# A change to a kernel

A Trainium2 kernel in raw Bass. Each change is traced through the code before it is run; then its result is given, and at the end why.

## The inputs

From the reference program:

~~~python
D_MODEL = 1024
BATCH = 1
SEQ = 512
DEPTH = 2
N_MIXERS = 4
DN_ALPHA = (2.0 * DEPTH) ** 0.25
DN_BETA = (8.0 * DEPTH) ** -0.25
LN_EPS = 1e-5
GDN_HEADS = 8
GDN_DK = D_MODEL // GDN_HEADS
GDN_DV = D_MODEL // GDN_HEADS
GDN_CONV = 4
GDN_CHUNK = 64
RET_HEADS = 4
RET_DK = D_MODEL // RET_HEADS
RET_DV = 2 * D_MODEL // RET_HEADS
RET_CHUNK = 128
RET_ROPE_BASE = 10000.0
GMLP_CHUNK = 128
GMLP_WIDTH = 2 * D_MODEL
GMLP_GROUPS = 8
SB_HEADS = 16
SB_DH = D_MODEL // SB_HEADS
SB_BLOCK = 128
FFN_HIDDEN = ((8 * D_MODEL // 3 + 255) // 256) * 256
FFN_CONV = 3
F32 = jnp.float32
DEPTH_2 = 1
HG_HEADS = 4
HG_HD = 128
HG_WIDTH = HG_HEADS * HG_HD
HG_CHUNK = 64
NSA_HEADS = 8
NSA_KV_HEADS = 2
NSA_HD = 64
NSA_GROUP = NSA_HEADS // NSA_KV_HEADS
NSA_WIDTH = NSA_HEADS * NSA_HD
NSA_KV_WIDTH = NSA_KV_HEADS * NSA_HD
N_BRANCH = 3
CMP_BLOCK = 32
CMP_STRIDE = 16
CMP_HIDDEN = 256
SLC_BLOCK = 64
SLC_TOPK = 16
SLC_Q_CHUNK = 64
WIN = 512
WIN_Q_BLOCK = 128
ROPE_DIM = NSA_HD // 4
def setup_inputs(seed=0):
    out = dict(first_inputs(seed))
    for name, value in second_inputs(seed + 1).items():
        if name != "x":
            out[name + "_2"] = value
    return out
def setup_inputs(seed=0):
    import zlib
    import numpy as np
    out = dict(_drawn_inputs(seed))
    spreads = {}
    factors = {'cond_b': 8.0,
     'ada_b': 4.429,
     'ffn_conv_b': 8.0,
     'gdn_norm_w': 8.0,
     'norm1_g_2': 6.833,
     'hg_norm_g_2': 22.073,
     'q_norm_g_2': 93.804,
     'k_norm_g_2': 30.593,
     'pe_cmp_2': 200.0,
     'norm2_g_2': 20.198,
     'conv_b_2': 20.775}
    for name, (base, spread) in spreads.items():
        noise = np.random.default_rng([zlib.crc32(name.encode()), seed]).standard_normal(out[name].shape)
        drawn = base * np.exp(spread * noise) if base else spread * noise
        out[name] = __import__('jax').numpy.asarray(drawn.astype(out[name].dtype))
    for name, factor in factors.items():
        out[name] = (out[name] * factor).astype(out[name].dtype)
    return out
~~~

## The kernel

This version passes the check below. Parts that the changes do not touch are left out, as marked.

~~~python
from contextlib import ExitStack
import numpy as np
import concourse.bass as bass
from concourse import mybir
ACT = mybir.ActivationFunctionType
ALU = mybir.AluOpType
F32 = mybir.dt.float32
I32 = mybir.dt.int32
AX = mybir.AxisListType.X
P = 128
D = 1024
T = 512
KC = D // P
# ... lines 14 to 23 left out
NH, NG, ND = 8, 2, 64
CB, CS = 32, 16
NCMP = (T - CB) // CS + 1
# ... lines 27 to 33 left out
        self.n, self.plan, self.engine = 0, plan, engine
    def tick(self, *name):
        self.n += 1
        if name:
            self.plan[(self.engine, *name)] = self.n
        return 1
# ... lines 40 to 72 left out
def program(nc, dr, out, plan):
    loads = load_order()
    load_at = {key: n for n, key in enumerate(loads)}
    with ExitStack() as ctx:
# ... lines 77 to 80 left out
        B = [ctx.enter_context(nc.psum_tensor(f"bank{i}", [P, 512], F32)) for i in range(8)]
        B4 = [b[:, :].rearrange("p (i c) -> p i c", c=P) for b in B]
        pe_done, act_done, dve_done, pool_done = (sem(n) for n in ("pe_done", "act_done", "dve_done", "pool_done"))
# ... lines 84 to 93 left out
        PE, AC, DV, PO = (Steps(plan, e) for e in ("pe", "act", "dve", "pool"))
        DONE = {"pe": pe_done, "act": act_done, "dve": dve_done, "pool": pool_done}
        def at(*name):
            return plan.get(name, 1)
# ... lines 98 to 101 left out
        ident = sb("ident", [P, P])
# ... lines 103 to 113 left out
        gvec = sb("gvec", [P, 16])
# ... lines 115 to 120 left out
        def region(offset, *shape):
            size = int(np.prod(shape))
            v = arena[:, offset:offset + size]
            if len(shape) == 2:
                v = v.rearrange("p (a b) -> p a b", b=shape[1])
            if len(shape) == 3:
                v = v.rearrange("p (a b c) -> p a b c", b=shape[1], c=shape[2])
            return v
# ... lines 129 to 195 left out
        before, bias1 = small[:, 56:64], small[:, 48:56]
# ... lines 197 to 232 left out
        def act_first(act):
            act.wait_ge(vectors_in, 16 * N_VECTORS)
            nc.scalar.activation(evec[:, 1, :], cvec[:, 2, :], ACT.Silu).then_inc(act_done, AC.tick())
            for n in range(2):
                act.wait_ge(pe_done, at("pe", "cond", "rows", n))
                nc.scalar.activation(first_rows[n], B[n][:, :], ACT.Copy).then_inc(act_done, AC.tick("cond", "rows", n))
            act.wait_ge(dve_done, at("dve", "condition"))
            wide = before.rearrange("p (k o) -> p k o", o=1).to_broadcast([P, KC, 32])
            nc.scalar.activation(e32, wide, ACT.Silu).then_inc(act_done, AC.tick("e32"))
            nc.scalar.activation(evec[:, 0, :], before, ACT.Silu).then_inc(act_done, AC.tick("conditions"))
            for name, dst in (("wab", wab), ("gvec", gvec), ("sel", sel[0:GH]), ("gconv", gconv), ("ones", ones)):
                load(name, dst, gdn_in)
            for m in range(4):
                act.wait_ge(pe_done, at("pe", "first", "rows", m))
                nc.scalar.activation(first_rows[2 + m], B[4 + m][:, :], ACT.Copy).then_inc(act_done, AC.tick("first", "rows", m))
# ... lines 248 to 289 left out
        def dve_ada(dve, i, l, k0=0, k1=KC):
# ... lines 291 to 305 left out
            for k in range(k0, k1):
                if k == 0:
                    ins = nc.vector.tensor_scalar(acc, w[:, :, 0, :], evec[:, e, 0:1], None, ALU.mult)
                else:
                    dve.wait_ge(dve_done, ada_step[0])
                    ins = nc.vector.scalar_tensor_tensor(out=acc, in0=w[:, :, k, :], scalar=evec[:, e, k:k + 1], in1=acc,
# ... lines 312 to 331 left out
        def gdn_ahead(pe, s0, s1):
            for s in range(s0, min(s1, 7 * AHEAD_OUT)):
                n, k = s // 7, s % 7
                if k == 0:
                    if n >= 2:
                        pe.wait_ge(dve_done, at("dve", "gdn_out", "ahead", n - 2))
# ... lines 338 to 344 left out
                if k == 6:
                    ins.then_inc(pe_done, PE.tick("gdn_out", "ahead", n))
        def dve_ahead(dve, tag, i, n, bank):
            g = mod1 if i < 2 else mod
            dve.wait_ge(pe_done, at("pe", tag, "ahead", n))
            nc.vector.scalar_tensor_tensor(out=XT[:, n, :], in0=B[bank][:, :], scalar=g[:, i, 16 + n:17 + n], in1=XT[:, n, :],
                                           op0=ALU.mult, op1=ALU.add).then_inc(dve_done, DV.tick(tag, "ahead", n))
        def pe_gdn_out(pe):
# ... lines 353 to 355 left out
            for n in (4, 5):
                pe.wait_ge(dve_done, at("dve", tag, "ahead", n - 2))
# ... lines 358 to 540 left out
        def act_down(act, i, has_squares=True):
# ... lines 542 to 548 left out
            for p in range(KC // 2):
# ... lines 550 to 557 left out
                nc.scalar.activation(up_m1[0], B[p % 2][:, 0:TH], ACT.Copy).then_inc(act_done, AC.tick(tag, "m1", p))
                act.wait_ge(pe_done, at("pe", tag, "M7", p))
                nc.scalar.activation(up_m7, B[4 + p % 2][:, 0:TH], ACT.Copy).then_inc(act_done, AC.tick(tag, "m7", p))
# ... lines 561 to 589 left out
        def dve_down(dve, i, gate, mi, has_mean, has_squares=True):
# ... lines 591 to 593 left out
            def add(n, half, src, gated, name=None):
# ... lines 595 to 598 left out
                ins = nc.vector.scalar_tensor_tensor(out=x, in0=src, scalar=g[:, mi, gate + n:gate + n + 1], in1=x, op0=ALU.mult, op1=ALU.add)
# ... lines 600 to 703 left out
        def dve_layer_norm(dve, tag, stats, which, i, sc, sh, scaled):
# ... lines 705 to 724 left out
            for m, part in enumerate(parts):
# ... lines 726 to 730 left out
                nc.vector.tensor_tensor(x, x, wide(rstd, part), ALU.mult).then_inc(dve_done, DV.tick(tag, "normed", c, n0))
# ... lines 732 to 736 left out
        def dve_whole_norm(dve, tag):
# ... lines 738 to 741 left out
            for n in range(KC):
                nc.vector.tensor_tensor(XT[:, n, :], XT[:, n, :], B[2][:, :], ALU.subtract).then_inc(dve_done, DV.tick())
                if n == 3:
                    dve.wait_ge(act_done, at("act", tag, "rstd"))
                    dve.wait_ge(dve_done, DV.n)
                    for m in range(4):
                        nc.vector.tensor_tensor(XT[:, m, :], XT[:, m, :], rstd, ALU.mult).then_inc(dve_done, DV.tick(tag, "normed", m))
                if n > 3:
                    dve.wait_ge(dve_done, DV.n)
                    nc.vector.tensor_tensor(XT[:, n, :], XT[:, n, :], rstd, ALU.mult).then_inc(dve_done, DV.tick(tag, "normed", n))
# ... lines 752 to 754 left out
        def act_rsqrt(act, out_, src, eps):
            nc.scalar.activation(out_, src, ACT.Ln, bias=gvec[:, eps:eps + 1]).then_inc(act_done, AC.tick())
            act.wait_ge(act_done, AC.n)
            return nc.scalar.activation(out_, out_, ACT.Exp, scale=-0.5)
        def act_layer_norm(act, tag, stats, hooks):
# ... lines 760 to 767 left out
            for c, cols in enumerate(HALVES):
                for n in range(KC):
                    act.wait_ge(dve_done, at("dve", tag, "normed", c, n))
# ... lines 771 to 775 left out
        def act_square_norm(act, tag, stats):
# ... lines 777 to 782 left out
            for n in range(KC):
                act.wait_ge(dve_done, at("dve", tag, "normed", n))
# ... lines 785 to 789 left out
        def pool_layer_norm(pool, tag, after="modulated"):
# ... lines 791 to 797 left out
        def act_rms(act, tag, stats, hooks=None):
            begin(None, None, tag)
            if hooks is None:
                act.wait_ge(pe_done, at("pe", stats, "sums", KC - 1))
                act_rsqrt(act, rstd, B[3][:, :], 5).then_inc(act_done, AC.tick(tag, "rstd"))
                for n in range(KC):
                    act.wait_ge(dve_done, at("dve", tag, "normed", n))
                    nc.scalar.activation(HT[:, n, :], HT[:, n, :], ACT.Identity, bias=comb_v[:, 1, n:n + 1])\
                        .then_inc(act_done, AC.tick(tag, "modulated", n))
            else:
# ... lines 808 to 811 left out
                for c, cols in enumerate(HALVES):
                    for n in range(KC):
                        act.wait_ge(dve_done, at("dve", tag, "normed", c, n))
# ... lines 815 to 819 left out
        def dve_rms(dve, tag, which, sc, sh, affine=None):
            begin(None, None, tag)
            dve_combine(dve, which, 2, sc, sh, None)
            if affine is not None:
                dve.wait_ge(act_done, at("act", tag, "rstd"))
                dve.wait_ge(dve_done, DV.n)
                for n in range(KC):
                    dve.wait_ge(pool_done, at("pool", affine, "affine", n))
                    nc.vector.scalar_tensor_tensor(out=HT[:, n, :], in0=XT[:, n, :], scalar=comb_v[:, 0, n:n + 1], in1=rstd,
                                                   op0=ALU.mult, op1=ALU.mult).then_inc(dve_done, DV.tick(tag, "normed", n))
            else:
                dve.wait_ge(dve_done, DV.n)
                for c, cols in enumerate(HALVES):
                    dve.wait_ge(act_done, at("act", tag, "rstd", c))
                    for n in range(KC):
                        nc.vector.scalar_tensor_tensor(out=HT[:, n, cols], in0=XT[:, n, cols], scalar=comb_v[:, 0, n:n + 1], in1=rstd[:, cols],
                                                       op0=ALU.mult, op1=ALU.mult).then_inc(dve_done, DV.tick(tag, "normed", c, n))
# ... lines 837 to 880 left out
        def dve_up(dve, i):
# ... lines 882 to 899 left out
            def taps(j, out_, src, half, name):
                dve.wait_ge(act_done, at("act", tag, name, j))
                for m in range(1, 3):
# ... lines 903 to 906 left out
                    last.then_inc(dve_done, DV.tick(tag, "conv" if half == 0 else "conv_u", j))
# ... lines 908 to 915 left out
            def ada(j, half):
                first_blocks = {1: (0, 0, 2), 2: (0, 2, 5), 3: (0, 5, 8), 7: (1, 0, 4), 8: (1, 4, 8)}
                step = 2 * j + half - 1
# ... lines 919 to 959 left out
        def act_keep_m1(act, i, j):
# ... lines 961 to 964 left out
            nc.scalar.activation(up_kept(j), up_bank(j)[:, 0:TH], ACT.Copy).then_inc(act_done, AC.tick(tag, "m1", j))
# ... lines 966 to 968 left out
        def act_up(act, i):
# ... lines 970 to 982 left out
            def keep_m7(j):
# ... lines 984 to 986 left out
                nc.scalar.activation(up_m7, B[2 + j % 2][:, 0:TH], ACT.Copy).then_inc(act_done, AC.tick(tag, "m7", j))
            for j in range(FC + 1):
# ... lines 989 to 996 left out
                if j:
                    act.wait_ge(dve_done, at("dve", tag, "conv", j - 1))
                    nc.scalar.activation(ffn_y[:, (j - 1) % 2, :], ffn_y[:, (j - 1) % 2, :], ACT.Silu).then_inc(act_done, AC.tick(tag, "gate", j - 1))
# ... lines 1000 to 1041 left out
        def pe_gdn(pe):
# ... lines 1043 to 1099 left out
            def vtok(h):
# ... lines 1101 to 1104 left out
                pe.wait_ge(act_done, at("act", "gdn", "silu", h, 2))
# ... lines 1106 to 1122 left out
            for h in range(GH):
# ... lines 1124 to 1129 left out
                def ahead(n0, n1):
                    if h + 2 < GH:
                        pe_dense4(pe, ("gdn", h + 2), n0, n1)
                    elif h + 1 == GH:
                        gdn_ahead(pe, 24 + n0, 24 + n1)
# ... lines 1135 to 1185 left out
                nc.tensor.matmul(B[5][:, 0:P], G["kd4"][:, 0, :], G["U4"][:, 0, :], start=True, stop=True).then_inc(pe_done, PE.tick("gdn", "kv", h, 0))
# ... lines 1187 to 1190 left out
                for i in range(1, NT):
# ... lines 1192 to 1199 left out
                    if i < NT - 1:
                        nc.tensor.matmul(B[5][:, 0:P], G["kd4"][:, i, :], gdn_vn[:, i % 2, :], start=True, stop=True)\
                            .then_inc(pe_done, PE.tick("gdn", "kv", h, i))
# ... lines 1203 to 1212 left out
        def act_gdn(act):
# ... lines 1214 to 1218 left out
            nc.scalar.activation(S1[0:GH, :], B[3][0:GH, :], ACT.Abs, bias=gvec[0:GH, 2:3]).then_inc(act_done, AC.tick())
            nc.scalar.activation(S2[0:GH, :], B[3][0:GH, :], ACT.Relu, bias=gvec[0:GH, 2:3]).then_inc(act_done, AC.tick())
# ... lines 1221 to 1223 left out
            nc.scalar.activation(small[0:GH, 40:41], gvec[0:GH, 1:2], ACT.Exp).then_inc(act_done, AC.tick())
# ... lines 1225 to 1247 left out
            def silu(h, u):
# ... lines 1249 to 1253 left out
                nc.scalar.activation(G[("qs", "ks", "vs")[u]], G[("cq", "ck", "cv")[u]], ACT.Silu).then_inc(act_done, AC.tick("gdn", "silu", h, u))
            def square(h, u):
                act.wait_ge(act_done, at("act", "gdn", "silu", h, u))
# ... lines 1257 to 1259 left out
            def roots(h):
# ... lines 1261 to 1264 left out
                nc.scalar.activation(G["r2"], B[2][:, :], ACT.Ln, bias=gvec[:, 5:6]).then_inc(act_done, AC.tick())
# ... lines 1266 to 1271 left out
            def gate(h):
# ... lines 1273 to 1275 left out
                nc.scalar.activation(G["zs"], B[1][:, :], ACT.Silu).then_inc(act_done, AC.tick("gdn", "z", h))
            def lower(h):
                act.wait_ge(pe_done, at("pe", "gdn", "LT", h))
                nc.scalar.activation(G["LT"], B[4][:, :], ACT.Copy).then_inc(act_done, AC.tick("gdn", "LT", h))
            def oroot(h):
# ... lines 1281 to 1284 left out
                nc.scalar.activation(G["ro"], B[3][:, :], ACT.Ln, bias=gvec[:, 5:6]).then_inc(act_done, AC.tick("gdn", "oln", h))
# ... lines 1286 to 1299 left out
            for h in range(GH):
# ... lines 1301 to 1318 left out
                nc.scalar.activation(G["U"], B[2][:, :], ACT.Copy).then_inc(act_done, AC.tick("gdn", "U", h))
                act.wait_ge(pe_done, at("pe", "gdn", "W", h))
                nc.scalar.activation(G["W"], B[3][:, :], ACT.Copy).then_inc(act_done, AC.tick("gdn", "W", h))
# ... lines 1322 to 1326 left out
                nc.scalar.activation(OT_g[:, h, :], B[3][:, :], ACT.Copy, scale=gvec[:, 0:1]).then_inc(act_done, AC.tick("gdn", "oc", h))
# ... lines 1328 to 1331 left out
        def dve_conv4(dve, h, u, j0=0, j1=4):
            out_, src = G[("cq", "ck", "cv")[u]], B[u % 2]
            if j0 == 0:
                dve.wait_ge(pe_done, at("pe", "gdn", "proj", h, u))
                if h:
                    dve.wait_ge(act_done, at("act", "gdn", "silu", h - 1, u))
            for j in range(j0, j1):
# ... lines 1339 to 1341 left out
                else:
                    dve.wait_ge(dve_done, conv_step[0])
                    ins = nc.vector.scalar_tensor_tensor(out=out_[:, j:], in0=src[:, 0:T - j], scalar=tap, in1=out_[:, j:],
# ... lines 1345 to 1347 left out
        def dve_gdn(dve):
# ... lines 1349 to 1416 left out
            def normed(h):
                dve.wait_ge(act_done, at("act", "gdn", "ro", h))
                dve.wait_ge(dve_done, at("dve", "gdn", "gated", h))
                nc.vector.tensor_tensor(OT_g[:, h, :], OT_g[:, h, :], G["ro"], ALU.mult).then_inc(dve_done, DV.tick("gdn", "out", h))
# ... lines 1421 to 1428 left out
            for h in range(GH):
# ... lines 1430 to 1481 left out
                for i in range(NT):
# ... lines 1483 to 1488 left out
                    if i < NT - 1:
                        dve.wait_ge(pe_done, at("pe", "gdn", "kv", h, i))
# ... lines 1491 to 1632 left out
        def act_keep_out(act, name, p):
            act.wait_ge(pe_done, at("pe", "ret_out", name, p))
            if name == "M1":
                if p == 0:
                    act.wait_ge(dve_done, at("dve", "ret", "c", "g", RH - 1, 1))
                nc.scalar.activation(out_m1[p], out_banks[p][0][:, 0:TH], ACT.Copy).then_inc(act_done, AC.tick("ret_out", "m1", p))
            else:
                if p >= 2:
                    act.wait_ge(dve_done, at("dve", "ret_out", "bt", p - 2))
                nc.scalar.activation(out_m7[p % 2], out_banks[p][1][:, 0:TH], ACT.Copy).then_inc(act_done, AC.tick("ret_out", "m7", p))
# ... lines 1643 to 1768 left out
        def pe_ret(pe):
# ... lines 1770 to 1788 left out
            def first_products(kind, h):
# ... lines 1790 to 1796 left out
                for a in range(2):
                    if kind == "v" and h:
                        if a == 0:
                            pe.wait_ge(dve_done, at("dve", "ret", "centred", h - 1, 3))
                        else:
                            pe.wait_ge(act_done, at("act", "ret", "std", h - 1))
# ... lines 1803 to 1879 left out
        def dve_ret(dve):
# ... lines 1881 to 1946 left out
            def scaled(h):
                dve.wait_ge(act_done, at("act", "ret", "std", h))
# ... lines 1949 to 2020 left out
            dve.wait_ge(act_done, at("act", "ret", "std", RH - 1))
# ... lines 2022 to 2038 left out
        def act_keep_ret(act, name, kind, h, a, before):
# ... lines 2040 to 2043 left out
            nc.scalar.activation(dst, src, ACT.Copy).then_inc(act_done, AC.tick("ret", name.lower(), kind, h, a))
        def ret_hooks(act):
            return {(0, 5): lambda: act_keep_ret(act, "M1", "qk", 0, 0, None), (0, 7): lambda: act_keep_ret(act, "M1", "qk", 0, 1, None)}
        def act_ret(act):
# ... lines 2048 to 2059 left out
            def root(h):
                act_root_tables()
                act.wait_ge(pe_done, at("pe", "ret", "var", h))
                act_rsqrt(act, R["rs"], B[5 - 4 * (h % 2)][:, :], 5).then_inc(act_done, AC.tick("ret", "std", h))
            keep("M7", "qk", 0, None)
            for h in range(RH):
# ... lines 2066 to 2071 left out
                for a in range(2):
                    act.wait_ge(pe_done, at("pe", "ret", "M2", "v", h, a))
                    nc.scalar.activation(ret_V[:, a, 0:TH], B[Y + a][:, 0:TH], ACT.Copy).then_inc(act_done, AC.tick("ret", "v", h, a))
# ... lines 2075 to 2077 left out
                for u in range(4):
# ... lines 2079 to 2081 left out
                    nc.scalar.activation(ret_G[:, u, :], B[Y + u][:, :], ACT.Silu).then_inc(act_done, AC.tick("ret", "gate", h, u))
                for c in range(4):
                    act.wait_ge(pe_done, at("pe", "ret", "o", h, c))
                    nc.scalar.activation(OT_r[:, 4 * h + c, :], B[X + c][:, :], ACT.Copy).then_inc(act_done, AC.tick("ret", "o", h, c))
# ... lines 2086 to 2102 left out
        NX = region(o, 8, T); o += 8 * T
        HI = region(o, NT, T); o += NT * T
        VSW = region(o, NT, 280); o += NT * 280
        COSF = region(o, T); o += T
        SINF = region(o, T); o += T
# ... lines 2108 to 2167 left out
        def act_mix_front(act, units_out):
# ... lines 2169 to 2171 left out
            nc.scalar.activation(SINF, angle[1], ACT.Sin).then_inc(act_done, AC.tick())
            nc.scalar.activation(COSF, angle[2], ACT.Sin).then_inc(act_done, AC.tick())
# ... lines 2174 to 2184 left out
        def dve_mix_front(dve):
            def step(ins):
                ins.then_inc(dve_done, DV.tick())
                dve.wait_ge(dve_done, DV.n)
# ... lines 2189 to 2222 left out
        def halves(v, l):
# ... lines 2224 to 2227 left out
        def pe_hg(pe):
# ... lines 2229 to 2231 left out
            for h in range(HH):
# ... lines 2233 to 2256 left out
                for i in range(NT):
# ... lines 2258 to 2260 left out
                    if i < NT - 1:
                        if i:
                            pe.wait_ge(dve_done, at("dve", "hg", "S", h, i - 1))
                        nc.tensor.matmul(B[5][:, 0:P], tiles(hgb["KD"])[:, i, :], hv, start=True, stop=True)\
                            .then_inc(pe_done, PE.tick("hg", "kv", h, i))
# ... lines 2266 to 2274 left out
        def dve_hg(dve):
# ... lines 2276 to 2283 left out
            for h in range(HH):
                q, k = QH[:, h, :], KH[:, h, :]
                def diff(h, t):
# ... lines 2287 to 2293 left out
                    if kind == "diag":
                        b8 = b.rearrange("p (n e) -> p n e", e=8)
                        ins = nc.vector.tensor_tensor(d.rearrange("p (n e) -> p n e", e=8), b8, b8[:, :, x:x + 1].to_broadcast([P, T // 8, 8]),
                                                      ALU.subtract)
                    elif kind == "level":
# ... lines 2299 to 2303 left out
                        ins = nc.vector.tensor_tensor(dup, up, ref, ALU.subtract)
                    elif kind == "qe":
                        ins = nc.vector.tensor_copy(d, b)
                    else:
                        b4 = tiles(b)
                        ins = nc.vector.tensor_tensor(tiles(d), b4[:, :, P - 1:P].to_broadcast([P, NT, P]), b4, ALU.subtract)
# ... lines 2310 to 2322 left out
                for t, (kind, x) in enumerate(TASKS):
# ... lines 2324 to 2332 left out
                    if kind == "diag":
                        if t >= 3:
                            dve.wait_ge(pe_done, at("pe", "hg", "task", h, t - 3))
                        ins = nc.vector.scalar_tensor_tensor(out=HP[t % 3], in0=d, scalar=1.0, in1=q, op0=ALU.min, op1=ALU.mult)
                    elif kind == "level":
                        if x > 3:
                            dve.wait_ge(pe_done, at("pe", "hg", "task", h, t - 1))
                        ins = nc.vector.tensor_tensor(halves(hgb["QL"], x)[1], halves(d, x)[1], halves(q, x)[1], ALU.mult)
                    elif kind == "qe":
                        dve.wait_ge(pool_done, at("pool", "hg", "k", h, t - 1))
                        ins = nc.vector.tensor_tensor(hgb["QE"], d, q, ALU.mult)
                    else:
                        ins = nc.vector.tensor_tensor(HP[t % 3], d, k, ALU.mult)
# ... lines 2346 to 2361 left out
                for i in range(NT - 1):
                    dve.wait_ge(pe_done, at("pe", "hg", "kv", h, i))
                    if i == 0:
                        ins = nc.vector.tensor_copy(hgS[:, 0, :], B[5][:, 0:P])
                    else:
                        dve.wait_ge(dve_done, DV.n)
                        ins = nc.vector.scalar_tensor_tensor(out=hgS[:, i % 2, :], in0=hgS[:, (i - 1) % 2, :], scalar=small[:, 16 + i:17 + i],
# ... lines 2369 to 2372 left out
        def pool_hg(pool):
            begin(pool, "pool", "mix")
            pool.wait_ge(dve_done, at("dve", "hg", "zeros"))
            for h in range(HH):
                k = KH[:, h, :]
                for t, (kind, x) in enumerate(TASKS[:12]):
                    pool.wait_ge(dve_done, at("dve", "hg", "q", h, t))
                    if kind == "diag":
                        p8 = HP[t % 3].rearrange("p (n e) -> p n e", e=8)
                        k8 = k.rearrange("p (n e) -> p n e", e=8)
                        ins = nc.gpsimd.tensor_tensor(p8, p8, k8[:, :, x:x + 1].to_broadcast([P, T // 8, 8]), ALU.mult)
                    else:
                        ins = nc.gpsimd.tensor_tensor(halves(hgb["KL"], x)[0], halves(HD[t % 3], x)[0], halves(k, x)[0], ALU.mult)
                    ins.then_inc(pool_done, PO.tick("hg", "k", h, t))
            PO.mark("end", "mix")
        def act_hg(act):
# ... lines 2389 to 2398 left out
            for h in range(HH):
# ... lines 2400 to 2408 left out
                nc.scalar.activation(hgb["KD"], B[3][:, :], ACT.Copy).then_inc(act_done, AC.tick("hg", "kd", h))
# ... lines 2410 to 2416 left out
                act_units(act, units_out, units_done(h, HG_SLOTS - 1))
                act_root_tables()
                act.wait_ge(pe_done, at("pe", "hg", "oss", h))
                act_rsqrt(act, hgb["AT"], B[5][:, :], 5).then_inc(act_done, AC.tick("hg", "ostd", h))
            act.wait_ge(act_done, AC.n)
            nc.scalar.activation(VSW[:, :, 256:280], VSW[:, :, 256:280], ACT.Sigmoid).then_inc(act_done, AC.tick())
            AC.mark("end", "mix")
        sqn = [region(work + m * T, T) for m in range(2)]
        rsn = [region(work + 2 * T, T), region(work + 3 * T, T)]
        tan = region(work + 4 * T, T)
        XP = region(0, 2, CB, 2 * NCMP)
        o = 4 * CB * NCMP
        SIL = region(o, 2, 256); o += 512
        HID = region(o, 4, 2 * NCMP); o += 8 * NCMP
        assert o <= 4 * HH * T
        o = work
        Pn = [region(o + m * 2 * T, 2 * NT, P) for m in range(3)]; o += 6 * T
        PTn = [region(o + m * 2 * T, 2, T) for m in range(2)]; o += 4 * T
        tri = region(o, T); o += T
        KCMP = region(o, 32); o += 32
        VCMP = region(o, 2, ND); o += 2 * ND
        assert o <= 26000
        SB = ((0, 1), (6, 7))
        NORMED = [4, 0, 1, 2, 3, 6, 7]
# ... lines 2441 to 2448 stand in the diff
            def ahead(n, k0=0, k1=4):
                if n >= 2 and k0 == 0:
                    pe.wait_ge(dve_done, at("dve", "mix_out", "ahead", n - 2))
                ins = out_steps(pe, "mix_out", n, MIX_BANK[n], lambda c: GH_[:, c, :], k0, k1, k0 == 0, k1 == 4)
                if k1 == 4:
                    ins.then_inc(pe_done, PE.tick("mix_out", "ahead", n))
                    if n == KC - 1:
                        used(("mix_out", 0))
            begin(None, None, "nsa")
            pe.wait_ge(act_done, at("act", "mix", "unit", len(UNITS) - 1))
            pe.wait_ge(dve_done, at("dve", "hg", "out", HH - 2))
            ahead(0, 0, 3)
            ahead(1, 0, 3)
            begin(pe, "pe", "nsa")
            def ss(n):
                pe.wait_ge(act_done, at("act", "nsa", "sq", n))
                nc.tensor.matmul(B[n % 2][:, :], headsum[:, :], sqn[n % 2], start=True, stop=True).then_inc(pe_done, PE.tick("nsa", "ss", n))
            def compress(s0, s1):
                for s in range(s0, min(s1, 2 * CB)):
                    kv, l = 1 - s // CB, s % CB
                    if l == 0:
# ... lines 2470 to 2513 stand in the diff
                    for i in range(NT):
                        for g in range(NG):
                            last = nc.tensor.matmul(B4[SB[n % 2][g]][:, i, 0:NCMP], NX[half(g), r, i * P:(i + 1) * P], KCMP[half(g), 0:NCMP],
                                                    start=True, stop=True)
                else:
                    for g in range(NG):
                        last = nc.tensor.matmul(B[SB[n % 2][g]][:, 0:(i + 1) * P], NX[half(g), r, i * P:(i + 1) * P],
                                                NX[half(g), 5 + b, 0:(i + 1) * P], start=True, stop=True)
                last.then_inc(pe_done, PE.tick("nsa", "score", n))
            def values(n):
                r, b, i = ITEMS[n]
                pe.wait_ge(act_done, at("act", "nsa", "pt", n, 1))
                if b == 0:
                    if r:
                        pe.wait_ge(dve_done, at("dve", "nsa", "o", r - 1))
                    for g in range(NG):
                        last = nc.tensor.matmul(B[4 + g][half(g), :], VCMP[0:NCMP, g, :], PTn[n % 2][0:NCMP, g, :], start=True, stop=True)
                else:
                    for j in range(i + 1):
                        for g in range(NG):
                            last = nc.tensor.matmul(B[4 + g][half(g), i * P:(i + 1) * P], VSW[:, j, (b - 1) * P + g * ND:(b - 1) * P + (g + 1) * ND],
                                                    PTn[n % 2][:, g, j * P:(j + 1) * P], start=False, stop=True, skip_group_check=True)
# ... lines 2536 to 2546 stand in the diff
                        if b == 0:
                            last = nc.tensor.transpose(B4[2 + g][0:NCMP, j, :], Pn[n % 3][:, 4 * g + j, 0:NCMP], ident[:, :])
                        else:
                            last = nc.tensor.transpose(B4[2 + g][:, j, :], Pn[n % 3][:, 4 * g + j, :], ident[:, :])
                    last.then_inc(pe_done, PE.tick("nsa", "pt", n, g))
                if n:
                    values(n - 1)
            values(len(ITEMS) - 1)
            PE.mark("end", "nsa")
        def act_nsa(act):
            begin(act, "act", "nsa")
            act_root_tables()
            for n, c in enumerate(NORMED):
                if n >= 2:
                    act.wait_ge(pe_done, at("pe", "nsa", "ss", n - 2))
                nc.scalar.activation(sqn[n % 2], NX[:, c, :], ACT.Square).then_inc(act_done, AC.tick("nsa", "sq", n))
                act.wait_ge(pe_done, at("pe", "nsa", "ss", n))
                if n >= 2:
                    act.wait_ge(dve_done, at("dve", "nsa", "normed", n - 2))
# ... lines 2566 to 2577 stand in the diff
                if n >= 3:
                    act.wait_ge(pe_done, at("pe", "nsa", "pt", n - 3, 1))
                if b == 0:
                    for g in range(NG):
                        act.wait_ge(dve_done, at("dve", "nsa", "max", n, g))
                        nc.scalar.activation(Pn[n % 3][:, 4 * g:4 * g + 4, 0:NCMP], B4[SB[n % 2][g]][:, :, 0:NCMP], ACT.Exp, scale=SCALE)\
                            .then_inc(act_done, AC.tick("nsa", "exp", n, g))
                else:
                    for g in range(NG):
# ... lines 2587 to 2592 left out
            for n, (r, b, i) in enumerate(ITEMS):
# ... lines 2594 to 2597 left out
                for g in range(NG):
                    act.wait_ge(pe_done, at("pe", "nsa", "pt", n, g))
                    if b == 0:
                        ins = nc.scalar.activation(PTn[n % 2][0:NCMP, g, :], B[2 + g][0:NCMP, :], ACT.Copy)
                    else:
                        ins = nc.scalar.activation(PTn[n % 2][:, g, 0:(i + 1) * P], B[2 + g][:, 0:(i + 1) * P], ACT.Copy)
                    ins.then_inc(act_done, AC.tick("nsa", "pt", n, g))
            AC.mark("end", "nsa")
        def dve_nsa(dve):
            begin(dve, "dve", "nsa")
            def step(ins):
                ins.then_inc(dve_done, DV.tick())
                dve.wait_ge(dve_done, DV.n)
            def blocks_of(kv):
                for g in range(NG):
                    for a in range(2):
                        tok = NX[half(g), 4 + kv, a * CS:a * CS + NCMP * CS].rearrange("p (n l) -> p l n", l=CS)
                        dst = XP[half(g), kv, a * CS:(a + 1) * CS, g * NCMP:(g + 1) * NCMP]
                        pos = pecmp[half(g), kv, a * CS:(a + 1) * CS].rearrange("p (l o) -> p l o", o=1).to_broadcast([ND, CS, NCMP])
                        ins = nc.vector.tensor_tensor(dst, tok, pos, ALU.add)
                ins.then_inc(dve_done, DV.tick("nsa", "blocks", kv))
            blocks_of(1)
            nc.vector.memset(tri[:, 0:3 * P], 0.0).then_inc(dve_done, DV.tick())
# ... lines 2621 to 2640 stand in the diff
                r, b, i = ITEMS[n]
                dve.wait_ge(pe_done, at("pe", "nsa", "score", n))
                if b == 0:
                    S = [B4[SB[n % 2][g]][:, :, 0:NCMP] for g in range(NG)]
                    m4 = [small[:, 24 + 4 * g:28 + 4 * g] for g in range(NG)]
                    for g in range(NG):
                        ins = nc.vector.tensor_tensor(S[g], S[g], cm, ALU.add)
                    step(ins)
                    for g in range(NG):
                        ins = nc.vector.reduce_max(m4[g], S[g], AX)
                    step(ins)
                    for g in range(NG):
                        nc.vector.tensor_tensor(S[g], S[g], m4[g].rearrange("p (i o) -> p i o", o=1).to_broadcast([P, NT, NCMP]), ALU.subtract)\
                            .then_inc(dve_done, DV.tick("nsa", "max", n, g))
                else:
                    for g in range(NG):
                        S, c = B[SB[n % 2][g]], 2 * (n % 2) + g
# ... lines 2658 to 2664 stand in the diff
                dve.wait_ge(act_done, at("act", "nsa", "exp", n, 1))
                if b == 0:
                    Pc = Pn[n % 3][:, :, 0:NCMP]
                    s8 = small[:, 32:40]
                    step(nc.vector.reduce_sum(s8, Pc, AX))
                    step(nc.vector.reciprocal(s8, s8))
                    for g in range(NG):
                        s4 = s8[:, 4 * g:4 * g + 4]
                        step(nc.vector.tensor_tensor(s4, s4, valid, ALU.mult))
                        step(nc.vector.tensor_tensor(s4, s4, VSW[:, :, 256 + 3 * (NG * 2 * g + r)], ALU.mult))
                        w4 = s4.rearrange("p (i o) -> p i o", o=1).to_broadcast([P, NT, NCMP])
                        nc.vector.tensor_tensor(Pc[:, 4 * g:4 * g + 4, :], Pc[:, 4 * g:4 * g + 4, :], w4, ALU.mult)\
                            .then_inc(dve_done, DV.tick("nsa", "p", n, g))
                else:
                    c = 40 + 2 * (n % 2)
                    step(nc.vector.reciprocal(small[:, c:c + 2], small[:, c:c + 2]))
# ... lines 2681 to 2689 left out
        def pool_nsa(pool):
            begin(pool, "pool", "nsa")
            for g in range(NG):
                other = (1 - g) * NCMP
                ins = nc.gpsimd.memset(XP[half(g), :, :, other:other + NCMP], 0.0)
            ins.then_inc(pool_done, PO.tick("nsa", "zeros"))
            PO.mark("end", "nsa")
        def dve_o(dve, r):
            last_item = max(n for n, item in enumerate(ITEMS) if item[0] == r)
            dve.wait_ge(pe_done, at("pe", "nsa", "pv", last_item))
            nc.vector.tensor_copy(HT[half(0), 4 + r, :], B[4][half(0), :])
            nc.vector.tensor_copy(HT[half(1), 4 + r, :], B[5][half(1), :]).then_inc(dve_done, DV.tick("nsa", "o", r))
        comb = sb("comb", [P, P + 8])
        headsum = sb("headsum", [P, P])
        rot = sb("rot", [P, P])
        w2c = sb("w2c", [P, 2, 2, ND])
# ... lines 2706 to 2708 left out
        def load(name, dst, landed):
            nc.scalar.dma_start(dst[tuple([slice(None)] * len(dst.shape))], dr[name]).then_inc(landed, 16)
# ... lines 2711 to 2866 left out
    last = np.arange(NCMP) * CS + CB - 1
# ... lines 2868 to 2908 left out
    for half in range(2):
# ... lines 2910 to 2957 left out
    nsa = w[512:].reshape(NG, 4, ND, D).transpose(1, 0, 2, 3).reshape(512, D)
# ... lines 2959 to 2977 left out
~~~

## The check

Each version is built for the chip and then run in the instruction-level simulator with its race detector on. The run must end, and the outputs must be finite and agree with the reference within bounds. A version can fail by a data race, a semaphore race, a deadlock, NaN or inf, wrong values, a read of memory that it has not written, or a refusal by the build. The simulator fills memory that was never written with NaN and refuses most reads of bytes that still belong to an earlier tile.

## Change 1, to the kernel above

~~~diff
--- before.py
+++ after.py
@@ -2441,8 +2441,9 @@
         GAIN = {0: 0, 1: 0, 2: 0, 3: 0, 4: 1, 6: 2, 7: 3}
         SCALE = ND ** -0.5
         ITEMS = [(r, b, i) for r in range(4) for b, i in [(0, 0)] + [(b, i) for b in (1, 2) for i in range(NT)]]
-        MIX_BANK = [6, 7, 6, 7, 6, 7, 6, 7]
-        MIX_AHEAD = {0: 2, 1: 3, 3: 4, 4: 5, 5: 6}
+        MIX_BANK = [6, 7, 6, 7, 6, 7, 6, 3]
+        MIX_AHEAD = {0: 2, 1: 3, 2: 4, 3: 5, 4: 6}
+        CMP_ROWS = (slice(0, 2 * NCMP), slice(ND, ND + 2 * NCMP))
         def half(g):
             return slice(ND * g, ND * g + ND)
         def pe_nsa(pe):
@@ -2470,44 +2471,49 @@
                         pe.wait_ge(dve_done, at("dve", "nsa", "blocks", kv))
                         pe.wait_ge(pool_done, at("pool", "nsa", "zeros"))
                     w = slot_of(pe, ("cmp", kv, l // 16)).rearrange("p (l n) -> p l n", n=256)
-                    last = nc.tensor.matmul(B[4 + kv][0:2 * NCMP, 0:256], XP[:, kv, l, :], w[:, l % 16, :], start=(l == 0), stop=(l == CB - 1))
+                    last = nc.tensor.matmul(B[4 + kv][CMP_ROWS[l % 2], 0:256], XP[:, kv, l, :], w[:, l % 16, :], start=(l < 2), stop=(l >= CB - 2))
                     if l % 16 == 15:
                         last.then_inc(pe_done, PE.tick("nsa", "cmp1", kv, l // 16))
                         used(("cmp", kv, l // 16))
             ss(0)
             ahead(0, 3, 4)
             ahead(1, 3, 4)
-            for n, c in enumerate(NORMED):
-                if n + 1 < len(NORMED):
-                    ss(n + 1)
-                compress(10 * n, 10 * n + 5)
+            def rotate(n):
+                pe.wait_ge(dve_done, at("dve", "nsa", "normed", n))
+                nc.tensor.matmul(B[2 + n % 2][:, :], rot[:, :], NX[:, NORMED[n], :], start=True, stop=True).then_inc(pe_done, PE.tick("nsa", "rot", n))
+            LAST = len(NORMED) - 1
+            for n in range(LAST):
+                ss(n + 1)
+                compress(12 * n, 12 * n + 6)
                 if n in MIX_AHEAD:
                     ahead(MIX_AHEAD[n])
-                pe.wait_ge(dve_done, at("dve", "nsa", "normed", n))
-                nc.tensor.matmul(B[2 + n % 2][:, :], rot[:, :], NX[:, c, :], start=True, stop=True).then_inc(pe_done, PE.tick("nsa", "rot", n))
-                compress(10 * n + 5, 10 * n + 10)
+                rotate(n)
+                compress(12 * n + 6, 12 * n + 12)
             for kv in (1, 0):
-                pe.wait_ge(act_done, at("act", "nsa", "silu", kv))
+                pe.wait_ge(act_done, at("act", "nsa", "halves", kv))
+                if kv:
+                    pe.wait_ge(dve_done, at("dve", "mix_out", "ahead", KC - 2))
                 for hc in range(2):
-                    last = nc.tensor.transpose(B[6][:, (2 * kv + hc) * 2 * NCMP:(2 * kv + hc + 1) * 2 * NCMP],
-                                               SIL[0:2 * NCMP, kv, hc * P:(hc + 1) * P], ident[0:2 * NCMP, 0:2 * NCMP])
+                    for m, rows_ in enumerate(CMP_ROWS):
+                        last = nc.tensor.matmul(B[6][:, (2 * kv + hc) * 2 * NCMP:(2 * kv + hc + 1) * 2 * NCMP], SIL[rows_, kv, hc * P:(hc + 1) * P],
+                                                ident[rows_, rows_], start=(m == 0), stop=(m == 1))
             last.then_inc(pe_done, PE.tick("nsa", "hidT"))
-            ahead(7)
+            pe.wait_ge(dve_done, at("dve", "nsa", "rotated", LAST - 1))
+            ahead(KC - 1, 0, 2)
             pe.wait_ge(act_done, at("act", "nsa", "hid"))
-            pe.wait_ge(dve_done, at("dve", "nsa", "rotated", len(NORMED) - 1))
             for g in range(NG):
                 blk = slice(g * NCMP, (g + 1) * NCMP)
                 for hc in range(2):
-                    nc.tensor.matmul(B[2][half(g), 0:NCMP], w2c[:, 0, hc, :], HID[:, hc, blk], start=(hc == 0), stop=(hc == 1))
+                    nc.tensor.matmul(B[4][half(g), 0:NCMP], w2c[:, 0, hc, :], HID[:, hc, blk], start=(hc == 0), stop=(hc == 1))
                 for hc in range(2):
-                    last = nc.tensor.matmul(B[3][0:NCMP, g * ND:(g + 1) * ND], HID[:, 2 + hc, blk], w2c[:, 1, hc, :],
+                    last = nc.tensor.matmul(B[5][0:NCMP, g * ND:(g + 1) * ND], HID[:, 2 + hc, blk], w2c[:, 1, hc, :],
                                             start=(hc == 0), stop=(hc == 1))
             last.then_inc(pe_done, PE.tick("nsa", "cmp2"))
-            pe.wait_ge(act_done, at("act", "nsa", "cmp2"))
+            rotate(LAST)
             def scores(n):
                 r, b, i = ITEMS[n]
-                if n == 1:
-                    pe.wait_ge(dve_done, at("dve", "mix_out", "ahead", KC - 1))
+                if n == 0:
+                    pe.wait_ge(act_done, at("act", "nsa", "cmp2"))
                 if n >= 2:
                     pe.wait_ge(act_done, at("act", "nsa", "exp", n - 2, 1))
                 if b == 0:
@@ -2536,11 +2542,15 @@
                 last.then_inc(pe_done, PE.tick("nsa", "pv", n))
             scores(0)
             scores(1)
+            ahead(KC - 1, 2, 4)
             for n, (r, b, i) in enumerate(ITEMS):
                 if n + 2 < len(ITEMS):
                     scores(n + 2)
                 for g in range(NG):
                     pe.wait_ge(dve_done, at("dve", "nsa", "p", n, g))
+                    if n == 0:
+                        pe.wait_ge(dve_done, at("dve", "nsa", "rotated", LAST))
+                        pe.wait_ge(dve_done, at("dve", "mix_out", "ahead", KC - 1))
                     if n:
                         pe.wait_ge(act_done, at("act", "nsa", "pt", n - 1, g))
                     for j in range(NT if b == 0 else i + 1):
@@ -2566,12 +2576,14 @@
                 act_rsqrt(act, rsn[n % 2], B[n % 2][:, :], 5).then_inc(act_done, AC.tick("nsa", "std", n))
             for kv in (1, 0):
                 act.wait_ge(pe_done, at("pe", "nsa", "cmp1", kv, 1))
-                nc.scalar.activation(SIL[0:2 * NCMP, kv, :], B[4 + kv][0:2 * NCMP, 0:256], ACT.Silu).then_inc(act_done, AC.tick("nsa", "silu", kv))
+                for rows_ in CMP_ROWS:
+                    ins = nc.scalar.activation(SIL[rows_, kv, :], B[4 + kv][rows_, 0:256], ACT.Copy)
+                ins.then_inc(act_done, AC.tick("nsa", "halves", kv))
             act.wait_ge(pe_done, at("pe", "nsa", "hidT"))
-            nc.scalar.activation(HID[:, :, :], B[6][:, 0:8 * NCMP].rearrange("p (a n) -> p a n", a=4), ACT.Copy).then_inc(act_done, AC.tick("nsa", "hid"))
+            nc.scalar.activation(HID[:, :, :], B[6][:, 0:8 * NCMP].rearrange("p (a n) -> p a n", a=4), ACT.Silu).then_inc(act_done, AC.tick("nsa", "hid"))
             act.wait_ge(pe_done, at("pe", "nsa", "cmp2"))
-            nc.scalar.activation(KCMP[:, 0:NCMP], B[2][:, 0:NCMP], ACT.Copy).then_inc(act_done, AC.tick())
-            nc.scalar.activation(VCMP[0:NCMP, :, :], B[3][0:NCMP, 0:2 * ND].rearrange("p (g d) -> p g d", g=2), ACT.Copy)\
+            nc.scalar.activation(KCMP[:, 0:NCMP], B[4][:, 0:NCMP], ACT.Copy).then_inc(act_done, AC.tick())
+            nc.scalar.activation(VCMP[0:NCMP, :, :], B[5][0:NCMP, 0:2 * ND].rearrange("p (g d) -> p g d", g=2), ACT.Copy)\
                 .then_inc(act_done, AC.tick("nsa", "cmp2"))
             def exp(n):
                 r, b, i = ITEMS[n]
@@ -2621,20 +2633,6 @@
             nc.vector.tensor_copy(tri[:, 3 * P:4 * P], causal[:, 2, :]).then_inc(dve_done, DV.tick())
             dve_ahead(dve, "mix_out", 2, 0, MIX_BANK[0])
             dve_ahead(dve, "mix_out", 2, 1, MIX_BANK[1])
-            for n, c in enumerate(NORMED):
-                dve.wait_ge(act_done, at("act", "nsa", "std", n))
-                nc.vector.scalar_tensor_tensor(out=NX[:, c, :], in0=NX[:, c, :], scalar=gvec[:, 8 + GAIN[c]:9 + GAIN[c]], in1=rsn[n % 2],
-                                               op0=ALU.mult, op1=ALU.mult).then_inc(dve_done, DV.tick("nsa", "normed", n))
-                dve.wait_ge(pe_done, at("pe", "nsa", "rot", n))
-                nc.vector.tensor_tensor(tan, B[2 + n % 2][:, :], SINF, ALU.mult).then_inc(dve_done, DV.tick())
-                step(nc.vector.tensor_tensor(NX[:, c, :], NX[:, c, :], COSF, ALU.mult))
-                nc.vector.tensor_tensor(NX[:, c, :], NX[:, c, :], tan, ALU.add).then_inc(dve_done, DV.tick("nsa", "rotated", n))
-                dve.wait_ge(dve_done, DV.n)
-                if c == 4:
-                    blocks_of(0)
-                if n in MIX_AHEAD:
-                    dve_ahead(dve, "mix_out", 2, MIX_AHEAD[n], MIX_BANK[MIX_AHEAD[n]])
-            dve_ahead(dve, "mix_out", 2, 7, MIX_BANK[7])
             cm = cmask[:, :, 0:NCMP]
             valid = cmask[:, :, 31:32].rearrange("p i o -> p (i o)")
             def front(n):
@@ -2658,7 +2656,29 @@
                         nc.vector.tensor_tensor_reduce(out=S[:, 0:(i + 1) * P], in0=S[:, 0:(i + 1) * P], in1=tri[:, (3 - i) * P:4 * P],
                                                        scale=-SCALE, scalar=3e38, op0=ALU.add, op1=ALU.min,
                                                        accum_out=small[:, 20 + c:21 + c]).then_inc(dve_done, DV.tick("nsa", "max", n, g))
+            def normed(n):
+                c = NORMED[n]
+                dve.wait_ge(act_done, at("act", "nsa", "std", n))
+                nc.vector.scalar_tensor_tensor(out=NX[:, c, :], in0=NX[:, c, :], scalar=gvec[:, 8 + GAIN[c]:9 + GAIN[c]], in1=rsn[n % 2],
+                                               op0=ALU.mult, op1=ALU.mult).then_inc(dve_done, DV.tick("nsa", "normed", n))
+            def rotated(n):
+                c = NORMED[n]
+                dve.wait_ge(pe_done, at("pe", "nsa", "rot", n))
+                nc.vector.tensor_tensor(tan, B[2 + n % 2][:, :], SINF, ALU.mult).then_inc(dve_done, DV.tick())
+                step(nc.vector.tensor_tensor(NX[:, c, :], NX[:, c, :], COSF, ALU.mult))
+                nc.vector.tensor_tensor(NX[:, c, :], NX[:, c, :], tan, ALU.add).then_inc(dve_done, DV.tick("nsa", "rotated", n))
+                dve.wait_ge(dve_done, DV.n)
+            for n in range(len(NORMED) - 1):
+                normed(n)
+                rotated(n)
+                if n == 0:
+                    blocks_of(0)
+                if n in MIX_AHEAD:
+                    dve_ahead(dve, "mix_out", 2, MIX_AHEAD[n], MIX_BANK[MIX_AHEAD[n]])
+            normed(len(NORMED) - 1)
+            rotated(len(NORMED) - 1)
             front(0)
+            dve_ahead(dve, "mix_out", 2, KC - 1, MIX_BANK[KC - 1])
             for n, (r, b, i) in enumerate(ITEMS):
                 if n + 1 < len(ITEMS):
                     front(n + 1)
~~~

### Trace

**Step 1, the diff in order.**
- Constants: `MIX_BANK[7]` goes from 7 to 3. `MIX_AHEAD` becomes trips 0–4 → blocks 2–6. `CMP_ROWS` is new; NCMP = (512−32)/16+1 = 31, so the rows are 0:62 and 64:126.
- PE `compress`: `B[4+kv]` rows alternate with l; start is l<2, stop is l>=30.
- PE loop: six trips, 12 compress steps each; `rotate` becomes a function.
- PE hidden transpose: two accumulating identity matmuls into `B[6]`, with new waits on "halves" and ahead 6.
- PE block 7: `ahead(7,0,2)` in bank 3 after rotated 5, with `ahead(7,2,4)` after `scores(1)`.
- PE cmp2: banks 2,3 become 4,5. `rotate(LAST)` follows it, and the "cmp2" wait moves into `scores(0)`.
- PE probability transposes: at n==0 they also wait for rotated 6 and ahead 7.
- ACT: Copy into SIL by row half, Silu moved to HID, cmp2 read from banks 4,5.
- DVE: the loop moves below `front`; `dve_ahead` of block 7 comes after `front(0)`.

**Step 2, does compress cover its work?** Trips n=0..5 cover s=0..72, clipped at 2·CB=64. The kv=0 part starts at s=32, inside trip 2 (`compress(30,36)`), and waits "blocks",0, which DVE issues in trip 0. The old test c==4 is n==0, since `NORMED[0]` is 4. All steps are issued.

**Step 3, two open groups in one bank.** l=0 starts rows 0:62, l=1 starts rows 64:126, l=2 accumulates in the first. Would the second start clear the first group's bits? The Trainium skill's PSUM page makes the zero region the bank × the 32-partition quadrants written. Rows 0:62 touch quadrants 0,1 and 64:126 touch 2,3, so they are independent. Two column tiles may also use one bank at once. Each start=False write meets only its own columns and quadrants. The increment is at l%16==15, an odd l; matmuls complete in program order, so it also covers l=14.

**Step 4, operands.** XP has K=128 and M=62, with output starting at partition 64, a legal column position. SIL and `ident` at rows 64:126 have K=62, starting at 64 on both sides; `ident[64:126,64:126]` is a 62×62 identity. ACT reads PSUM and writes SBUF at the same start 64. All are legal, and nothing reads rows 62,63,126,127 of SIL.

**Step 5, values of the hidden layer.** Even and odd l sums are copied without Silu, and `SIL.T @ ident` is added over both halves: each column block holds the full sum over 32 l. Silu is then applied in writing HID. Taking Silu before the add would have been wrong; the code takes it after. Columns run to 8·31=248, inside the bank. Each pair starts and stops before the next pair starts, so the later bank-wide clear costs only bits, not data.

**Step 6, row tiles.** m=0 uses array rows 0–63 and m=1 rows 64–127, both into the same columns of `B[6]`. Can they collide? The skill's PSUM page warns that different row tiles may not access one bank at the same time and that software must order them. The code has no wait between m=0 and m=1, whereas `scores` gives its two row halves separate banks. This stays an open hazard on the chip. Both are accesses of one engine in queue order, starting and completing in program order; whether the detector counts them as a bank conflict cannot be read from these lines.

**Step 7, bank 6 before hidT.** Bank 6 last held ahead block 6, from trip 4. `pe.wait_ge(dve_done, at("dve", "mix_out", "ahead", KC - 2))` orders its evacuation. ACT reads it for HID, and PE waits "hid" before cmp2, hence before `scores(1)` writes banks 6,7. Bank 7's last block is now 5, evacuated before block 6 in DVE order, so the same wait covers the removed one.

**Step 8, banks 2 and 3.** rotate 5 used bank 3, and `rotated(5)` reads it. PE waits rotated 5 before `ahead(7,0,2)`. rotate 6 uses bank 2, whose last reader, rotated 4, precedes rotated 5. Block 7's accumulation stays open from k=0, but nothing else writes bank 3 until the n==0 transposes, which wait rotated 6 and ahead 7. Both banks are free by then.

**Step 9, banks 4 and 5.** cmp2 overwrites cmp1 sums. ACT read them under "halves", which PE waited for both kv. cmp2 groups run one after another, and all of `B[4][:,0:31]` is written by the two halves. `scores(0)` waits act "cmp2", before any `values` write there.

**Step 10, banks 0 and 1, NX reads.** ss(6) left bank 0 for ACT std 6. `rotate(LAST)` waits normed 6, which waits std 6, so `scores(0)` is safe. `scores(1)` reads `NX[6]` (n=5), rotated under the wait before block 7. `NX[7]` (n=6) is first read for b=2, item 5, issued in trip n=3, after the n==0 wait on rotated 6.

**Step 11, a cycle?** DVE trip 0 needs rot 0; PE issues it after ahead(2), which waits only DVE ahead 0, issued before the loop. ahead(4) in trip 2 needs DVE ahead 2 of trip 0; ahead(6) in trip 4 needs ahead 4 of trip 2. rotated(6) needs rot 6, after halves, hidT, hid and cmp2; ACT's part of that chain waits on DVE only as far as normed 4 (n=6). `front(0)` needs score 0, then `dve_ahead` 7 needs the second part, after `scores(1)`, which has no exp wait. PE then reaches `scores(2)`, waiting exp 0, fed by `front(0)`. No cycle.

**Step 12, DVE moves.** `rotated` waits rot n, itself behind normed n; `step` and the final `DV.n` wait order `tan`. `normed` and `rotated` are defined before use. `ahead` calls `used` once, at k1==4. The bodies of `out_steps` and `slot_of` are left out.

**Step 13, weighing.** Banks, waits and values close. The riskiest access is the row-tile pair in `B[6]`, closed only by TensorE program order; next come the interleaved groups in `B[4+kv]`, separated by quadrant. The forecast is a pass, with a bank conflict as the main alternative.

Verdict before the run: it passes the check (chance of passing: 75 in 100).

### Result

The version failed with a data race.

~~~text
PsumBankConflict: PSUM bank conflict (core 0): PE WRITE(bank6) and the earlier PE WRITE(bank6) both use PSUM bank 6, partitions 0-31, and nothing orders them: the earlier instruction is PE instruction #4754 and engine PE is only synchronized with PE instructions through #4748. PSUM collision: two Tensor Engine matmuls from different row tiles (stationary operands at SBUF partitions 0 and 64, tiling mode 64x128) write the same PSUM bank quadrant (partitions 0-127 and 0-127) without ordering. The PE array runs different row tiles of one tiling mode concurrently; on trn2 this is NRT error 1004 (PSUM_COLLISION) at 4 or more fp32 columns per matmul and silently wrong sums at 1-2 columns.
Prior Instruction I-7064 :  PE Matmult wait:S[dve_done]>=2135 out=[dt.float32@bank6_set+124:[[512, 128], [1, 62]]] in=[dt.float32@ident_set:[[128, 62], [1, 62]], dt.float32@arena_set+4224:[[26000, 62], [1, 128]]] start_tensor_calc=True stop_tensor_calc=False tile_size=(64, 128) tile_position=(0, 0) 
Current Instruction I-7065 :  PE Matmult out=[dt.float32@bank6_set+124:[[512, 128], [1, 62]]] in=[dt.float32@ident_set+8256:[[128, 62], [1, 62]], dt.float32@arena_set+1668224:[[26000, 62], [1, 128]]] start_tensor_calc=False stop_tensor_calc=True tile_size=(64, 128) tile_position=(64, 0) 
~~~

## Trying a fix

Step 6 found this pair: PE #4754 and its successor are the m=0 and m=1 matmuls for `kv` 1, `hc` 0, at column 124 of `B[6]`, from row tiles 0 and 64. Queue order is insufficient; completion waits must order all eight matmuls, including m=1 before the next m=0.

~~~diff
--- before.py
+++ after.py
@@ -2498,4 +2498,7 @@
                         last = nc.tensor.matmul(B[6][:, (2 * kv + hc) * 2 * NCMP:(2 * kv + hc + 1) * 2 * NCMP], SIL[rows_, kv, hc * P:(hc + 1) * P],
                                                 ident[rows_, rows_], start=(m == 0), stop=(m == 1))
+                        if kv or hc == 0 or m == 0:
+                            last.then_inc(pe_done, PE.tick())
+                            pe.wait_ge(pe_done, PE.n)
             last.then_inc(pe_done, PE.tick("nsa", "hidT"))
             pe.wait_ge(dve_done, at("dve", "nsa", "rotated", LAST - 1))
~~~

The first seven matmuls each increment `pe_done` and hold the next one until they complete; the eighth keeps the single "hidT" increment. Every change of row tile in `B[6]` is then ordered. The seven unnamed ticks shift later counts, which `plan` should follow. PE waits only on work already issued, so no cycle arises. The remaining risk is a later fault in the moved bank 3 accumulation or in left-out slot code. Chance of passing: 86 in 100.

The patched version passed the check.

The run confirms that ordered row tiles clear the bank conflict and that nothing after it fails the check; the patched version was not run on a chip. The patch cures the fault: tiles alternate 0 and 64 through all eight matmuls, so each of the seven waits separates a change of row tile. It gives up any overlap among these eight matmuls. The rest of the change stays in place.

## Why change 1 failed

The deciding rule is in the message and in the Trainium skill's PSUM page: different row tiles may not access one PSUM bank at the same time, and software must order them. Before the change the transposes read `SIL[0:2 * NCMP, ...]`, so all used the row tile at partition 0, where queue order suffices.

A chip would be harmed by the failing version: that page gives error 1004 for such pairs at 4 or more fp32 columns.

The trace in hindsight. Step 6 reached the right pair, array rows and rule, then left the case open because both are "accesses of one engine in queue order". Step 13 closed it "only by TensorE program order". That order does not separate the two writes: the Trainium skill's tensor engine page shows row-tile matmuls overlapping, starting about 4 ns apart, while still completing in order. Step 5 has the same gap: "Each pair starts and stops before the next pair starts" holds for the order of issue only. The m=1 matmul of one pair and the m=0 matmul of the next are also in different row tiles of one bank and the same quadrants, though their columns differ, and no wait between them covered the earlier one.

The printed code decided it: `ident[rows_, rows_]` with `CMP_ROWS` starting at 0 and `ND` = 64, and one `B[6]` slice for both m.

The recounts hold: 72 steps clipped at 64, 248 columns, item 5 in trip 3. Step 3 is sound for `compress`, because its halves differ in column tile while the stationary operand spans all 128 partitions.

To carry over. When a change splits a contraction into partition ranges that start in different row groups, check whether the partial matmuls write one PSUM bank and quadrant, at the same columns or at others: queue order on TensorE does not keep the writes of different row tiles of one tiling mode apart.
